# A change to a kernel

A Trainium2 kernel in raw Bass. Each change is traced through the code before it is run; then its result is given, and at the end why.

## The inputs

From the reference program:

~~~python
D_MODEL = 1024
BATCH = 1
SEQ = 512
DEPTH = 1
DEC_BATCH = 8
DEC_SEQ = 4
PAST_LEN = 512
PAGE_SIZE = 128
HEAD_DIM = 64
HEADS_PER_GROUP = 8
GROUP_WINDOWS = (128, 512, 2048)
GROUP_DILATIONS = (1, 4, 16)
N_GROUPS = 3
ATTN_HEADS = N_GROUPS * HEADS_PER_GROUP
ATTN_WIDTH = ATTN_HEADS * HEAD_DIM
ATTN_OUT_WIDTH = HEADS_PER_GROUP * HEAD_DIM
ROPE_THETA = 10000.0
CONV_DIM = D_MODEL
CONV_WIDTH = 31
N_BRANCHES = 2
IN_COLS = 3 * ATTN_WIDTH + 2 * CONV_DIM + N_BRANCHES * D_MODEL
PEER_HEADS = 8
N_KEYS = 128
N_EXPERTS = N_KEYS * N_KEYS
PEER_TOPK = 16
PEER_QDIM = 256
PEER_HALF = PEER_QDIM // 2
PEER_BLOCK = 256
RMS_EPS = 1e-6
LN_EPS = 1e-5
kernel_name = 'conformer_dilated_peer_hybrid_step'
F32 = jnp.float32
_drawn_inputs = setup_inputs
def setup_inputs(seed: int = 0) -> dict:
    key = jax.random.key(seed)
    ks = jax.random.split(key, 24)
    def nrm(k, shape, scale):
        return jax.random.normal(k, shape, F32) * scale
    lens = [min(w, PAST_LEN) for w in GROUP_WINDOWS]
    return {
        'x_prompt': nrm(ks[0], (BATCH, SEQ, D_MODEL), 1.0),
        'x_sample': nrm(ks[1], (DEC_BATCH, DEC_SEQ, D_MODEL), 1.0),
        'cache_kv_g1': nrm(ks[2], (DEPTH, DEC_BATCH, lens[0], 2, HEADS_PER_GROUP, HEAD_DIM), 1.0),
        'cache_kv_g2': nrm(ks[3], (DEPTH, DEC_BATCH, lens[1], 2, HEADS_PER_GROUP, HEAD_DIM), 1.0),
        'cache_kv_g3': nrm(ks[4], (DEPTH, DEC_BATCH, lens[2], 2, HEADS_PER_GROUP, HEAD_DIM), 1.0),
        'state_conv': nrm(ks[5], (DEPTH, DEC_BATCH, CONV_WIDTH - 1, CONV_DIM), 0.5),
        'norm1_w': 1.0 + nrm(ks[6], (DEPTH, D_MODEL), 0.02),
        'w_in': nrm(ks[7], (DEPTH, D_MODEL, IN_COLS), D_MODEL ** -0.5),
        'q_norm_w': 1.0 + nrm(ks[8], (DEPTH, HEAD_DIM), 0.02),
        'k_norm_w': 1.0 + nrm(ks[9], (DEPTH, HEAD_DIM), 0.02),
        'conv_w': nrm(ks[10], (DEPTH, CONV_WIDTH, CONV_DIM), CONV_WIDTH ** -0.5),
        'conv_b': nrm(ks[11], (DEPTH, CONV_DIM), 0.02),
        'conv_ln_g': 1.0 + nrm(ks[12], (DEPTH, CONV_DIM), 0.02),
        'conv_ln_b': nrm(ks[13], (DEPTH, CONV_DIM), 0.02),
        'w_conv_proj': nrm(ks[14], (DEPTH, CONV_DIM, D_MODEL), CONV_DIM ** -0.5),
        'w_attn_proj': nrm(ks[15], (DEPTH, ATTN_OUT_WIDTH, D_MODEL), ATTN_OUT_WIDTH ** -0.5),
        'w_out': nrm(ks[16], (DEPTH, D_MODEL, D_MODEL), D_MODEL ** -0.5),
        'norm2_w': 1.0 + nrm(ks[17], (DEPTH, D_MODEL), 0.02),
        'w_peer_q': nrm(ks[18], (DEPTH, D_MODEL, PEER_HEADS * PEER_QDIM), D_MODEL ** -0.5),
        'peer_sub_keys': nrm(ks[19], (DEPTH, PEER_HEADS, 2, N_KEYS, PEER_HALF), PEER_HALF ** -0.5),
        'expert_u': nrm(ks[20], (DEPTH, N_EXPERTS, D_MODEL), D_MODEL ** -0.5),
        'expert_v': nrm(ks[21], (DEPTH, N_EXPERTS, D_MODEL), PEER_HEADS ** -0.5),
    }
def setup_inputs(seed=0):
    import zlib
    import numpy as np
    out = dict(_drawn_inputs(seed))
    spreads = {}
    factors = {'q_norm_w': 19.938,
     'k_norm_w': 3.663,
     'conv_ln_g': 7.74,
     'conv_ln_b': 12.724,
     'norm2_w': 8.834}
    for name, (base, spread) in spreads.items():
        noise = np.random.default_rng([zlib.crc32(name.encode()), seed]).standard_normal(out[name].shape)
        drawn = base * np.exp(spread * noise) if base else spread * noise
        out[name] = __import__('jax').numpy.asarray(drawn.astype(out[name].dtype))
    for name, factor in factors.items():
        out[name] = (out[name] * factor).astype(out[name].dtype)
    return out
~~~

## The kernel

This version passes the check below. Parts that the changes do not touch are left out, as marked.

~~~python
from contextlib import ExitStack
import numpy as np
import concourse.bass as bass
from concourse import mybir
F32 = mybir.dt.float32
U32 = mybir.dt.uint32
ALU = mybir.AluOpType
ACT = mybir.ActivationFunctionType
AX = mybir.AxisListType.X
P = 128
D = 1024
DC = D // P
SEQ = 512
NT = SEQ // P
NB, NS = 8, 4
SMP = NB * NS
TOK = SEQ + SMP
PAST = 512
HD, HG, NG = 64, 8, 3
GW = HG * HD
AW = NG * GW
TAPS = 31
PAD = TAPS - 1
KEYS, TOPK, PH, HALF = 128, 16, 8, 128
# ... lines 25 to 28 left out
UPT = NT + 1
ACCW = HD + 2
C_ID, C_ONE, C_PREV, C_DIAG, C_STRIDE = 0, 128, 256, 384, 512
C_SELQ = 640
C_SELR = C_SELQ + 2 * SMP - 1
# ... lines 34 to 40 left out
def shape_constants():
# ... lines 42 to 58 left out
    half = HD // 2
    freq = (10000.0 ** (-np.arange(half, dtype=np.float64) / half)).astype(np.float32)
    m = np.arange(P)
    pos = [P * i + m for i in range(NT)] + [NT * m + i for i in range(NT)] + [PAST + m % NS]
    ang = (np.stack(pos).astype(np.float32)[:, :, None] * freq).astype(np.float64)
    trig = np.concatenate([np.cos(ang), -np.sin(ang), np.sin(ang)], axis=2).astype(np.float32)
    return c, np.ascontiguousarray(trig.transpose(1, 0, 2))
def tile_rows(i):
    return P if i < NT else SMP
# ... lines 68 to 75 stand in the diff
    NW = UNITS // UPT
    with ExitStack() as ctx:
        def sb(name, shape, dt=F32):
            return ctx.enter_context(nc.sbuf_tensor("f_" + name, shape, dt))
        def ps(name, shape):
            return ctx.enter_context(nc.psum_tensor("f_" + name, shape, F32))
        def sem(name):
            return ctx.enter_context(nc.semaphore("f_" + name))
        hT = sb("hT", [P, DC, TOK])
        wsb = sb("w", [P, 2, DC, 512])
# ... lines 86 to 97 left out
        qT = sb("qT", [P, 2, 4, SEQ])
        kT = sb("kT", [P, 2, 4, SEQ])
        vsb = sb("v", [P, 2, UPT, GW])
# ... lines 101 to 104 left out
        uT = sb("uT", [P, DC, PAD + SEQ])
        uS = sb("uS", [P, DC, NB, PAD + NS])
        sg = sb("sg", [P, 2, 512])
        gst = sb("gst", [P, 2, 512])
        vec = sb("vec", [P, DC, VEC])
        cw, cb, n1 = vec[:, :, 0:TAPS], vec[:, :, TAPS], vec[:, :, TAPS + 1]
        rows33 = gst[0:VEC, :, :].rearrange("p a b -> p (a b)")
# ... lines 112 to 129 left out
        chain = sem("chain")
        w_in = [sem("w_in0"), sem("w_in1")]
        z_ready = sem("z_ready")
# ... lines 133 to 151 left out
        sg_ready = sem("sg_ready")
        u_ready = sem("u_ready")
        g_ready = sem("g_ready")
        g_out = [sem("g_out0"), sem("g_out1")]
        cin_in = sem("cin_in")
# ... lines 157 to 191 stand in the diff
            return i == NT or (c == 1 and (g > 0 or i == NT - 1))
        def r_out_count(e):
            return 16 * sum(stored(qk_units[j]) for j in range(e % 3, e + 1, 3))
        def sub_batches(g, s):
            i, par = divmod(s, 2)
            heads = [par + 2 * j for j in range(4)]
            keys = [i - 1, i] if g == 0 and i else [i]
            return [(heads[:2], keys), (heads[2:], keys)] if g == 0 else [(heads, keys)]
# ... lines 200 to 210 stand in the diff
            eng.dma_start(xt[:, 0, :], a["x_prompt"][0, 0:P, :]).then_inc(x_in[0], 16)
            eng.dma_start(cst[:, :], a["consts"]).then_inc(small_in, 16)
            eng.dma_start(rows33[0:TAPS, :], a["conv_w"][0]).then_inc(small_in, 16)
            eng.dma_start(rows33[TAPS:TAPS + 1, :], a["conv_b"]).then_inc(small_in, 16)
            eng.dma_start(rows33[TAPS + 1:TAPS + 2, :], a["norm1_w"]).then_inc(small_in, 16)
            eng.dma_start(trig[:, :, :], trig_d).then_inc(small_in, 16)
            eng.dma_start(qkw[:, 0, :], a["q_norm_w"].to_broadcast([P, HD])).then_inc(small_in, 16)
            eng.dma_start(qkw[:, 1, :], a["k_norm_w"].to_broadcast([P, HD])).then_inc(small_in, 16)
            for i in range(1, UPT):
                if i >= 2:
                    eng.wait_ge(h_ready, i - 1)
                src = a["x_prompt"][0, P * i:P * (i + 1), :] if i < NT else a["x_sample"].rearrange("b s d -> (b s) d")
# ... lines 223 to 229 stand in the diff
                    eng.dma_start(wsb[:, m % 2, :, at:at + width], w_v[:, :, col:col + width]).then_inc(w_in[m % 2], 16)
        @block.gpsimd
        def _(eng):
            eng.memset(half_m[:, :], -0.5).then_inc(half_ready, 1)
            eng.memset(uT[:, :, 0:PAD], 0.0).then_inc(u_zero, 1)
# ... lines 235 to 239 left out
            for i in range(UPT):
                n = tile_rows(i)
                eng.wait_ge(sq_done, i + 1)
                eng.tensor_scalar(xss[0:n, 1:2], xss[0:n, 0:1], 1.0 / D, RMS_EPS, ALU.mult, ALU.add).then_inc(half_ready, 1)
                eng.wait_ge(half_ready, 2 + i)
                if i:
                    eng.wait_ge(h_ready, i)
                eng.tensor_tensor(xss[0:n, 2:3], xss[0:n, 1:2], half_m[0:n, 0:1], ALU.pow).then_inc(x_var, 1)
# ... lines 248 to 258 stand in the diff
                    eng.wait_ge(half_ready, own)
                    eng.tensor_tensor(ss[0:rows, 1, :], ss[0:rows, 1, :], half_m[0:rows, :], ALU.pow).then_inc(z_rstd, 1)
                    eng.wait_ge(z_rstd, e + 1)
                    if stored(n):
                        eng.wait_ge(r_ready, e + 1)
                        src = qkr[0:rows, e % 3, :]
                        if i < NT:
                            dst = a[f"kv{g}p"][0, 0].rearrange("t w h e -> t w (h e)")[:, 0, :]
                            dst = dst if g == 0 else order_view(dst, g, i)
                        elif c == 0:
                            dst = sc["q_smp"][g]
                        else:
# ... lines 271 to 277 stand in the diff
                        if i < NT:
                            dst = a[f"kv{g}p"][0, 0].rearrange("t w h e -> t w (h e)")[:, 1, :]
                            dst = dst if g == 0 else order_view(dst, g, i)
                        else:
                            dst = a[f"kv{g}s"][0].rearrange("b s w h e -> (b s) w (h e)")[:, 1, :]
                        eng.dma_start(dst, src).then_inc(v_out[g % 2], 16)
                    v += 1
                steps = attention_steps(n)
                if steps and steps[3] is not None:
                    g, s = steps[0], steps[3]
                    o = 8 * g + s
# ... lines 289 to 302 stand in the diff
                    eng.dma_start(a["conv_p"][0, 0], xt[0:PAD, 0, :]).then_inc(so_out[0], 16)
                else:
                    eng.dma_start(a["conv_s"][0, 4 * j - 4:4 * j].rearrange("b r d -> (b r) d"), xt[0:4 * PAD, j % 2, :]).then_inc(so_out[j % 2], 16)
            eng.wait_ge(so_out[0], 32)
            eng.wait_ge(so_out[1], 16)
            for j in range(2):
                eng.wait_ge(g_out[j], 16 * GLU // 2)
                eng.wait_ge(v_out[j], 16 * sum(2 if g == 0 else UPT for g in range(j, NG, 2)))
            for j in range(3):
                eng.wait_ge(r_out[j], r_out_count(len(qk_units) - 3 + j))
# ... lines 313 to 315 left out
        def _(eng):
# ... lines 317 to 329 left out
            for i in range(UPT):
                n = tile_rows(i)
# ... lines 332 to 336 left out
            eng.wait_ge(hT_ready, UPT)
            t = 0
            o = 0
            for n in range(UNITS):
                m, g, c, i = unit(n)
                if i == 0:
# ... lines 343 to 349 stand in the diff
                elif i < NT:
                    col = i * P
                    for k in range(DC):
                        mm = eng.matmul(z[:, :], wsb[:, m % 2, k, col:col + P], hT[:, k, 0:SEQ], start=(k == 0), stop=(k == DC - 1))
                else:
                    for j in range(4):
                        for k in range(DC):
                            mm = eng.matmul(z[:, SMP * j:SMP * (j + 1)], wsb[:, m % 2, k, P * j:P * (j + 1)], hT[:, k, SEQ:TOK],
                                            start=(k == 0), stop=(k == DC - 1))
                mm.then_inc(z_ready, 1)
                if n - 1 in tr_units:
                    e = qk_units.index(n - 1)
# ... lines 362 to 368 left out
                steps = attention_steps(n)
                if steps:
                    ga, s_, t_, o_ = steps
# ... lines 372 to 393 left out
                    if o_ is not None:
                        if o:
                            eng.wait_ge(st_ready, o)
                        eng.wait_ge(v_ready, UPT * (ga + 1))
                        for b, (heads, keys) in enumerate(sub_batches(ga, o_)):
# ... lines 399 to 401 left out
                            for j, h in enumerate(heads):
                                at = (b * len(heads) + j) * HD
                                for x, key in enumerate(keys):
                                    mm = eng.matmul(op[:, at:at + HD], pt[:, q % 4, (j * nk + x) * P:(j * nk + x + 1) * P],
# ... lines 406 to 410 left out
            for j in range(3):
# ... lines 412 to 414 left out
                for c in range(DC):
                    src = uT[:, c, SEQ:SEQ + PAD] if j == 0 else st4[:, c, 4 * j - 4:4 * j, :].rearrange("p b r -> p (b r)")
                    mm = eng.transpose(pp[0:w, c // 4, (c % 4) * P:(c % 4 + 1) * P], src, ident)
                mm.then_inc(so_ready, 1)
        @block.scalar
        def _(eng):
            for i in range(UPT):
                n = tile_rows(i)
                eng.wait_ge(x_in[i % 2], 16 * (i // 2 + 1))
                if i:
                    eng.wait_ge(h_ready, i)
                eng.activation(squares[0:n, :], xt[0:n, i % 2, :], ACT.Square, accum_out=xss[0:n, 0:1]).then_inc(sq_done, 1)
            t = e = 0
# ... lines 428 to 441 stand in the diff
                            eng.wait_ge(u_ready, 3 * k)
                        eng.activation(sg[:, i, :], zp[n % 2][:, :], ACT.Sigmoid).then_inc(z_free_a, 1)
                    elif i == NT:
# ... lines 445 to 452 stand in the diff
                        eng.wait_ge(g_out[k % 2], 16 * (k // 2))
                        eng.wait_ge(g_ready, k - 1)
                    eng.activation(gst[:, k % 2, 0:w], zp[n % 2][:, 0:w], ACT.Sigmoid).then_inc(g_ready, 1)
                    eng.wait_ge(g_ready, k + 1)
                    eng.sem_inc(z_free_a, 1)
                if n - 1 in tr_units:
                    gt, ct, it = unit(n - 1)[1:]
# ... lines 460 to 465 left out
                steps = attention_steps(n)
                if steps:
                    ga, s_, t_, o_ = steps
# ... lines 469 to 494 left out
        def _(eng):
            count = {"chain": 0}
            def link(ins):
                count["chain"] += 1
                ins.then_inc(chain, 1)
                eng.wait_ge(chain, count["chain"])
# ... lines 501 to 510 left out
            for j in range(2):
                eng.wait_ge(cp_ready, j + 1)
                for c2 in range(2):
                    src = pp[:, c2, :].rearrange("p (c x) -> p c x", c=4)[:, :, 0:4 * PAD]
                    for c in range(4):
                        ins = eng.tensor_copy(uS[:, 4 * c2 + c, 4 * j:4 * j + 4, 0:PAD], src[:, c, :].rearrange("p (b r) -> p b r", b=4))
# ... lines 517 to 527 left out
            for i in range(UPT):
                n = tile_rows(i)
# ... lines 530 to 534 left out
                at = P * i
                for b in range(2):
                    ins = eng.tensor_tensor(hT[:, 4 * b:4 * b + 4, at:at + n], pp[:, b, :].rearrange("p (c x) -> p c x", c=4)[:, :, 0:n],
                                            n1[:, 4 * b:4 * b + 4].unsqueeze(2).to_broadcast([P, 4, n]), ALU.mult)
                    if b:
# ... lines 540 to 552 stand in the diff
                    eng.wait_ge(z_rstd, e + 1)
                    fv += 1
                    signal(eng.tensor_tensor(qn[0:rows, :].rearrange("p (h d) -> p h d", h=HG), z[0:rows, :].rearrange("p (h d) -> p h d", h=HG),
                                             ss[0:rows, 1, :].unsqueeze(2).to_broadcast([rows, HG, HD]), ALU.mult), z_free_v, fv)
                    x = qn[0:rows, :].rearrange("p (h w d) -> p h w d", h=HG, w=2)
                    y = t2[0:rows, :].rearrange("p (h w d) -> p h w d", h=HG, w=2)
                    link(eng.tensor_tensor(t1[0:rows, :].rearrange("p (h d) -> p h d", h=HG), qn[0:rows, :].rearrange("p (h d) -> p h d", h=HG),
                                           rc[0:rows, c, table, :].unsqueeze(1).to_broadcast([rows, HG, HD]), ALU.mult))
                    for w in range(2):
                        link(eng.tensor_tensor(y[:, :, w, :], x[:, :, 1 - w, :],
                                               rs[0:rows, c, table, 32 * w:32 * w + 32].unsqueeze(1).to_broadcast([rows, HG, 32]), ALU.mult))
                    if e >= 3:
                        eng.wait_ge(tr_ready, sum(j in tr_units for j in qk_units[:e - 2]))
                        if r_out_count(e - 3):
# ... lines 567 to 573 stand in the diff
                    v += 1
                    ins = eng.tensor_copy(vsb[0:rows, g % 2, i, :], z[0:rows, :])
# ... lines 576 to 583 stand in the diff
                        u += 1
                        signal(eng.tensor_tensor(uT[:, ch, PAD:PAD + SEQ], z[:, :], sg[:, i - 2, :], ALU.mult), u_ready, u)
                        fv += 1
                        eng.sem_inc(z_free_v, 1)
                    elif i == NT:
                        eng.wait_ge(sg_ready, k + 1)
                        u += 1
                        for ch in range(2):
                            ins = eng.tensor_tensor(uS[:, 2 * k + ch, :, PAD:PAD + NS], z[:, (2 + ch) * SMP:(3 + ch) * SMP].rearrange("p (b s) -> p b s", b=NB),
                                                    sg[:, 0, ch * SMP:(ch + 1) * SMP].rearrange("p (b s) -> p b s", b=NB), ALU.mult)
                            if ch == 0:
                                link(ins)
# ... lines 596 to 601 stand in the diff
                    if s_ is not None:
                        for b, (heads, keys) in enumerate(sub_batches(ga, s_)):
                            q = sub_no[ga, s_, b]
                            so = 8 * ga + s_
                            nh, w = len(heads), P * len(keys)
# ... lines 607 to 613 left out
                            link(eng.scalar_tensor_tensor(out=sv, in0=ap_[q % 2][:, 0:nh * w].rearrange("p (h k) -> p h k", h=nh), scalar=QK_SCALE,
                                                          in1=mask.unsqueeze(1).to_broadcast([P, nh, w]), op0=ALU.mult, op1=ALU.add))
# ... lines 616 to 622 left out
                        o += 1
            eng.wait_ge(z_ready, UNITS)
            for c in range(DC):
                ins = eng.tensor_copy(st4[:, c, :, :], uS[:, c, :, NS:NS + PAD])
                if c == DC - 1:
# ... lines 628 to 649 stand in the diff
            return ctx.enter_context(nc.sbuf_tensor("s_" + name, shape, dt))
        def sem(name):
            return ctx.enter_context(nc.semaphore("s_" + name))
        k1 = sb("k1", [P, 2, GW])
        k2 = sb("k2", [P, 2, NS, GW])
# ... lines 655 to 665 left out
        S3 = sb("S3", [P, HG, NB])
# ... lines 667 to 682 left out
        chain = sem("chain")
# ... lines 684 to 694 left out
        def cache(g, b, w):
            rows = a[f"cache_kv_g{g + 1}"][0, b].rearrange("l w h e -> l w (h e)")[:, w, :]
            if g == 1:
                return rows.rearrange("(m r) x -> m r x", r=NS)
            if g == 2:
                return rows.rearrange("(m r) x -> m r x", r=16)[:, 0:NS, :]
            return rows
        block = ctx.enter_context(nc.Block())
        @block.sync
        def _(eng):
            for b in range(NB):
# ... lines 706 to 711 left out
                qrow = [sc["q_smp"][g][NS * b:NS * (b + 1), :] for g in range(NG)]
# ... lines 713 to 715 left out
            for b in range(NB):
# ... lines 717 to 724 left out
        def _(eng):
# ... lines 726 to 732 left out
            for g in range(NG):
                eng.dma_start(qn[:, g, :], sc["q_smp"][g]).then_inc(new_in, 16)
            for b in range(NB):
# ... lines 736 to 741 left out
            for b in range(NB):
# ... lines 743 to 751 left out
        def _(eng):
            count = [0]
            def link(ins):
                count[0] += 1
                ins.then_inc(chain, 1)
                eng.wait_ge(chain, count[0])
# ... lines 758 to 762 left out
            for b in range(NB):
# ... lines 764 to 766 left out
                link(eng.tensor_reduce(S[:, 0, :, NS * b:NS * (b + 1)].rearrange("p h s -> p s h"), by_head(pr1[:, 0, :, :]), AX, ALU.add))
                link(eng.tensor_tensor(pr3[:, 0, :], k3[:, s, :], q3[:, s, :], ALU.mult))
                link(eng.tensor_reduce(S3[:, :, b], pr3[:, 0, :].rearrange("p (h e) -> p h e", h=HG), AX, ALU.add))
                eng.wait_ge(pk_ready, b + 1)
                signal(eng.tensor_reduce(S[:, 1, :, NS * b:NS * (b + 1)].rearrange("p h s -> p s h"), by_head(pr2[:, s, :, :]), AX, ALU.add), k_used, b + 1)
            hb = [S[:, g, :, :].rearrange("p h (b s) -> p (h b) s", s=NS) for g in range(NG)]
            def rowmask(at, rows=HG * NB):
                return cst[:, at:at + NS].unsqueeze(1).to_broadcast([P, rows, NS])
            link(eng.scalar_tensor_tensor(out=hb[0], in0=hb[0], scalar=QK_SCALE, in1=rowmask(C_NEW1), op0=ALU.mult, op1=ALU.add))
            link(eng.tensor_scalar(S[:, 1, :, :], S[:, 1, :, :], QK_SCALE, None, ALU.mult))
            link(eng.tensor_tensor(hb[2], S3[:, :, :].rearrange("p h b -> p (h b)").unsqueeze(2).to_broadcast([P, HG * NB, NS]), rowmask(C_KEEP), ALU.mult))
            signal(eng.scalar_tensor_tensor(out=hb[2], in0=hb[2], scalar=QK_SCALE, in1=rowmask(C_DROP), op0=ALU.mult, op1=ALU.add), S_ready, 1)
# ... lines 779 to 781 left out
            link(eng.tensor_reduce(N[:, :, :], by_head(pn[:, :, :]), AX, ALU.add))
            link(eng.tensor_scalar(N[:, NS:6, :], N[:, NS:6, :], QK_SCALE, None, ALU.mult))
            link(eng.scalar_tensor_tensor(out=N[:, 0:NS, :], in0=N[:, 0:NS, :], scalar=QK_SCALE,
                                          in1=cst[0:SMP, C_BACK:C_BACK + NS].unsqueeze(2).to_broadcast([SMP, NS, HG]), op0=ALU.mult, op1=ALU.add))
# ... lines 786 to 796 left out
            link(eng.tensor_reduce(mx[:, :], R[:, :, :], AX, ALU.add))
            link(eng.tensor_reduce(den[:, 0, :], mx[:, :].rearrange("p (g h) -> p h g", g=NG), AX, ALU.add))
            link(eng.tensor_reduce(den[:, 1, :], N[:, :, :].rearrange("p d h -> p h d"), AX, ALU.add))
            link(eng.tensor_tensor(den[:, 0, :], den[:, 0, :], den[:, 1, :], ALU.add))
# ... lines 801 to 804 left out
            for b in range(NB):
# ... lines 806 to 809 left out
                link(eng.tensor_reduce(pw[:, s, :], PT[:, 2 * HG:3 * HG, NS * b:NS * (b + 1)], AX, ALU.add))
# ... lines 811 to 818 left out
            for d in range(1, 6):
                link(eng.tensor_tensor(pn[:, 0, :], pn[:, 0, :], pn[:, d, :], ALU.add))
            eng.wait_ge(v_sum, NB)
            link(eng.tensor_tensor(pn[:, 0, :], pn[:, 0, :], acc[0:SMP, :], ALU.add))
# ... lines 823 to 830 left out
        def _(eng):
# ... lines 832 to 839 left out
            for b in range(NB):
# ... lines 841 to 843 left out
                for t in range(NS):
                    at = C_SELQ + SMP - 1 - (NS * b + t)
                    for x, pr in enumerate((pr1, pr2)):
                        eng.matmul(acc[0:SMP, :], cst[:, at:at + SMP], pr[:, s, t, :], start=(b == 0 and t == 0 and x == 0), stop=False)
                at = C_SELR + (SMP - NS) - NS * b
                eng.matmul(acc[0:SMP, :], cst[:, at:at + SMP], pr3[:, s, :], start=False, stop=(b == NB - 1)).then_inc(v_sum, 1)
def mix(nc, a, sc, cst, yT, hs):
    HC = 2 * PH
    with ExitStack() as ctx:
        def sb(name, shape, dt=F32, c=ctx):
            return c.enter_context(nc.sbuf_tensor("m_" + name, shape, dt))
        def sem(name):
            return ctx.enter_context(nc.semaphore("m_" + name))
        wcp = sb("wcp", [P, DC, D])
        wap = sb("wap", [P, 4, D])
        wo = sb("wo", [P, DC, D])
# ... lines 860 to 862 left out
        cw = sb("cw", [P, NG, HG])
        ho = sb("ho", [P, GW])
        tmp = sb("tmp", [P, GW])
        hoT = sb("hoT", [P, 4, TOK])
        stat = sb("stat", [P, 2, TOK])
        sqy = sb("sqy", [P, 2, TOK])
        gt = sb("gt", [P, 2, 2, TOK])
        mT = sb("mT", [P, DC, TOK])
        vec = sb("vec", [P, 3, DC])
        x1 = sb("x1", [P, D])
        h2 = sb("h2", [P, D])
        rms = sb("rms", [P, 4])
        h2T = yT
        sk = sb("sk", [P, HC, HALF])
        skT = sb("skT", [P, HC, KEYS])
        qp = sb("qp", [P, 2, TOK])
        scs = sb("scs", [P, 2, UPT, KEYS])
        bank = [ctx.enter_context(nc.psum_tensor(f"m_b{i}", [P, 512], F32)) for i in range(8)]
        w_in = sem("w_in")
# ... lines 882 to 884 left out
        chain = sem("chain")
# ... lines 886 to 924 left out
        def _(eng):
            with nc.allow_non_contiguous_dma("short rows of small inputs"):
# ... lines 927 to 929 left out
            for i in range(NT):
                if i:
                    eng.wait_ge(ag_used, i)
                for g in range(NG):
                    eng.dma_start(ag[:, g, :, :].rearrange("p h w -> p (h w)"), sc["attn"][g][P * i:P * (i + 1), :]).then_inc(ag_in, 16)
                if i == 0:
                    eng.dma_start(wcp[:, :, :], a["w_conv_proj"][0].rearrange("(k p) c -> p k c", p=P)).then_inc(w_in, 16)
                    eng.dma_start(wap[:, :, :], a["w_attn_proj"][0].rearrange("(k p) c -> p k c", p=P)).then_inc(w_in, 16)
                    eng.dma_start(sk[:, :, :], a["peer_sub_keys"][0].rearrange("h t k c -> k (h t) c")).then_inc(sk_in, 16)
                    eng.dma_start(wo[:, :, :], a["w_out"][0].rearrange("(k p) c -> p k c", p=P)).then_inc(wo_in, 16)
            for c in range(DC):
                if c >= 2:
                    eng.wait_ge(mix_ready, c - 1)
                for w in range(2):
                    eng.dma_start(gt[:, c % 2, w, :], sc["gates"][DC * w + c]).then_inc(g_in[c % 2], 16)
            for i in range(UPT):
                n = tile_rows(i)
                if i:
                    eng.wait_ge(x1_out, 32 * i)
                src = a["x_prompt"][0, P * i:P * (i + 1), :] if i < NT else a["x_sample"].rearrange("b s d -> (b s) d")
                eng.dma_start(x1[0:n, :], src).then_inc(x_in, 16)
# ... lines 951 to 958 left out
        def _(eng):
# ... lines 960 to 962 left out
            eng.tensor_tensor(stat[:, 1, :], stat[:, 1, :], rms[:, 3:4].to_broadcast([P, TOK]), ALU.pow).then_inc(rstd_ready, 1)
            for i in range(UPT):
                n = tile_rows(i)
                eng.wait_ge(x1_sq, i + 1)
                eng.tensor_scalar(rms[0:n, 1:2], rms[0:n, 0:1], 1.0 / D, RMS_EPS, ALU.mult, ALU.add).then_inc(half_ready, 1)
# ... lines 968 to 970 left out
                at = P * i
                eng.dma_start(sc["x1"][at:at + n, :], x1[0:n, :]).then_inc(x1_out, 16)
                eng.wait_ge(h2T_ready, i + 1)
                eng.dma_start(sc["h2"][at:at + n, :], h2[0:n, :]).then_inc(x1_out, 16)
                eng.wait_ge(x1_out, 32 * (i + 1))
            for j in range(HC):
                eng.wait_ge(sc_ready, j + 1)
                for i in range(UPT):
                    n = tile_rows(i)
                    eng.dma_start(sc["scores"][P * i:P * i + n, KEYS * j:KEYS * (j + 1)], scs[0:n, j % 2, i, :]).then_inc(sc_out[j % 2], 16)
            for j in range(2):
                eng.wait_ge(sc_out[j], 16 * UPT * HC // 2)
        @block.tensor
        def _(eng):
            ident = cst[:, C_ID:C_ID + P]
            for i in range(UPT):
                n = tile_rows(i)
                src = ho if i < NT else hs
# ... lines 989 to 992 left out
                for c in range(4):
                    mm = eng.transpose(bank[0][:, P * c:P * c + n], src[0:n, P * c:P * (c + 1)], cst[0:n, C_ID:C_ID + n])
# ... lines 995 to 1001 left out
            for k in range(DC):
                eng.matmul(bank[2][:, :], ones, yT[:, k, 0:SEQ], start=(k == 0), stop=(k == DC - 1))
            for k in range(DC):
                mm = eng.matmul(bank[3][:, 0:SMP], ones, yT[:, k, SEQ:TOK], start=(k == 0), stop=(k == DC - 1))
            mm.then_inc(sum_ready, 1)
            eng.wait_ge(d_ready, 1)
            for k in range(DC):
                eng.wait_ge(sq_ready, k + 1)
                eng.matmul(bank[2][:, :], ones, sqy[:, k % 2, 0:SEQ], start=(k == 0), stop=(k == DC - 1))
                eng.matmul(bank[3][:, 0:SMP], ones, sqy[:, k % 2, SEQ:TOK], start=(k == 0), stop=(k == DC - 1)).then_inc(sq_used, 1)
            eng.wait_ge(w_in, 32)
            eng.wait_ge(hoT_ready, UPT)
            eng.wait_ge(skT_ready, 1)
            eng.wait_ge(var_ready, 1)
            for c in range(DC):
# ... lines 1017 to 1019 left out
                for k in range(4):
                    w = wap[:, k, P * c:P * (c + 1)]
                    eng.matmul(ba[:, :], w, hoT[:, k, 0:SEQ], start=(k == 0), stop=(k == 3))
                for k in range(4):
                    w = wap[:, k, P * c:P * (c + 1)]
                    eng.matmul(bs[:, SMP:2 * SMP], w, hoT[:, k, SEQ:TOK], start=(k == 0), stop=(k == 3))
                if c == 0:
                    eng.wait_ge(y_ready, DC)
                for k in range(DC):
                    eng.matmul(bc[:, :], wcp[:, k, P * c:P * (c + 1)], yT[:, k, 0:SEQ], start=(k == 0), stop=(k == DC - 1))
                for k in range(DC):
                    mm = eng.matmul(bs[:, 0:SMP], wcp[:, k, P * c:P * (c + 1)], yT[:, k, SEQ:TOK], start=(k == 0), stop=(k == DC - 1))
# ... lines 1032 to 1034 left out
            def out_proj(i):
                n = tile_rows(i)
# ... lines 1037 to 1043 left out
            for i in range(UPT):
                n = tile_rows(i)
                if i + 1 < UPT:
# ... lines 1047 to 1053 left out
            eng.wait_ge(h2T_ready, UPT)
            def query(j):
# ... lines 1056 to 1060 left out
                for k in range(DC):
                    eng.matmul(bm[:, :], wq[:, (j // 4) % 2, k, P * (j % 4):P * (j % 4 + 1)], h2T[:, k, 0:SEQ], start=(k == 0), stop=(k == DC - 1))
                for k in range(DC):
                    mm = eng.matmul(bs[:, 0:SMP], wq[:, (j // 4) % 2, k, P * (j % 4):P * (j % 4 + 1)], h2T[:, k, SEQ:TOK], start=(k == 0), stop=(k == DC - 1))
                mm.then_inc(q_ready, 1)
            query(0)
            for j in range(HC):
# ... lines 1068 to 1072 left out
                for i in range(UPT):
                    n = tile_rows(i)
# ... lines 1075 to 1078 left out
        def _(eng):
            for i in range(NT):
                eng.wait_ge(c_max, i + 1)
                eng.activation(cw[:, :, :], cw[:, :, :], ACT.Exp).then_inc(c_exp, 1)
            for k in range(DC):
# ... lines 1084 to 1086 left out
                eng.activation(sqy[:, k % 2, :], yT[:, k, :], ACT.Square).then_inc(sq_ready, 1)
            eng.wait_ge(vec_in, 48)
            for k in range(DC):
                eng.wait_ge(yn_ready, k + 1)
                eng.activation(yT[:, k, :], yT[:, k, :], ACT.Silu, scale=vec[:, 0, k:k + 1], bias=vec[:, 1, k:k + 1]).then_inc(y_ready, 1)
            for i in range(UPT):
                n = tile_rows(i)
# ... lines 1094 to 1098 left out
            for j in range(HC):
# ... lines 1100 to 1102 left out
                eng.activation(qp[:, j % 2, 0:SEQ], bank[2 * (j % 2)][:, :], ACT.Copy)
                eng.activation(qp[:, j % 2, SEQ:TOK], bank[2 * (j % 2) + 1][:, 0:SMP], ACT.Copy).then_inc(qs_ready, 1)
        @block.vector
        def _(eng):
            count = [0]
            def link(ins):
                count[0] += 1
                ins.then_inc(chain, 1)
                eng.wait_ge(chain, count[0])
# ... lines 1112 to 1114 left out
            for i in range(NT):
# ... lines 1116 to 1120 left out
                for g in range(NG):
                    ins = eng.tensor_tensor(cw[:, g, :], mxs[g], cg[:, 0, :], ALU.subtract)
# ... lines 1123 to 1127 left out
                for g in range(NG):
                    link(eng.tensor_tensor(cg[:, 1 + g, :], cw[:, g, :], dns[g], ALU.mult))
                link(eng.tensor_tensor(cg[:, 1, :], cg[:, 1, :], cg[:, 2, :], ALU.add))
                link(eng.tensor_tensor(cg[:, 1, :], cg[:, 1, :], cg[:, 3, :], ALU.add))
# ... lines 1132 to 1136 left out
                for g in range(NG):
                    link(eng.tensor_tensor(cg[:, 5 + g, :], cw[:, g, :], cg[:, 4, :], ALU.mult))
# ... lines 1139 to 1141 left out
                    if g:
                        ins = eng.tensor_tensor(ho[:, :], ho[:, :], tmp[:, :], ALU.add)
# ... lines 1144 to 1150 left out
            eng.wait_ge(hp_ready, UPT)
            signal(eng.tensor_copy(hoT[:, :, SEQ:TOK], bank[0][:, :].rearrange("p (c t) -> p c t", c=4)[:, :, 0:SMP]), hoT_ready, UPT)
# ... lines 1153 to 1160 left out
            link(eng.tensor_scalar(stat[:, 0, 0:SEQ], bank[2][:, :], 1.0 / D, None, ALU.mult))
            link(eng.tensor_scalar(stat[:, 0, SEQ:TOK], bank[3][:, 0:SMP], 1.0 / D, None, ALU.mult))
            for k in range(DC):
                eng.tensor_tensor(yT[:, k, :], yT[:, k, :], stat[:, 0, :], ALU.subtract).then_inc(d_ready, 1)
            eng.wait_ge(d_ready, DC)
            eng.wait_ge(sq_used, DC)
            link(eng.tensor_scalar(stat[:, 1, 0:SEQ], bank[2][:, :], 1.0 / D, LN_EPS, ALU.mult, ALU.add))
            signal(eng.tensor_scalar(stat[:, 1, SEQ:TOK], bank[3][:, 0:SMP], 1.0 / D, LN_EPS, ALU.mult, ALU.add), var_ready, 1)
            eng.wait_ge(rstd_ready, 1)
            for k in range(DC):
                eng.tensor_tensor(yT[:, k, :], yT[:, k, :], stat[:, 1, :], ALU.mult).then_inc(yn_ready, 1)
            for c in range(DC):
# ... lines 1173 to 1175 left out
                link(eng.tensor_tensor(gt[:, c % 2, 0, 0:SEQ], gt[:, c % 2, 0, 0:SEQ], bc[:, :], ALU.mult))
# ... lines 1177 to 1200 left out
            for j in range(HC):
                eng.wait_ge(s_ready, j + 1)
                if j >= 2:
                    eng.wait_ge(sc_out[j % 2], 16 * UPT * (j // 2))
                link(eng.tensor_copy(scs[:, j % 2, 0:NT, :], bank[4 + 2 * (j % 2)][:, :].rearrange("p (i k) -> p i k", i=NT)))
                signal(eng.tensor_copy(scs[0:SMP, j % 2, NT, :], bank[5 + 2 * (j % 2)][0:SMP, 0:KEYS]), sc_ready, j + 1)
def peer(nc, a, sc, cst):
# ... lines 1208 to 1211 left out
    with ExitStack() as ctx:
        def sb(name, shape, dt=F32):
            return ctx.enter_context(nc.sbuf_tensor("p_" + name, shape, dt))
        def sem(name):
            return ctx.enter_context(nc.semaphore("p_" + name))
# ... lines 1217 to 1252 left out
        chain = sem("chain")
# ... lines 1254 to 1269 left out
        def _(eng):
            for i in range(UPT):
                n, s, at = tile_rows(i), i % 2, P * i
                if i >= 2:
                    eng.wait_ge(idx_ready, PH * (i - 1))
                eng.dma_start(sco[0:n, s, :], sc["scores"][at:at + n, :]).then_inc(sc_in[s], 16)
                if i == 0:
                    eng.dma_start(w2[:, :], a["norm2_w"].to_broadcast([P, D])).then_inc(w2_in, 16)
# ... lines 1278 to 1281 left out
                if i < NT:
                    eng.dma_start(y[:, s, :], sc["x1"][at:at + n, :]).then_inc(y_in[s], 16)
                    eng.dma_start(h2[:, s, :], sc["h2"][at:at + n, :]).then_inc(y_in[s], 16)
                else:
                    eng.wait_ge(y4_zero, 1)
                    eng.dma_start(y[0:n, s, :], sc["x1"][at:at + n, :]).then_inc(y_in[s], 16)
                    for r in range(4):
                        eng.dma_start(h2[n * r:n * (r + 1), s, :], sc["h2"][at:at + n, :]).then_inc(y_in[s], 16)
            eng.wait_ge(idx_ready, PH * UPT)
            for r in range(4):
                for dst, src in ((idx4, idx), (gw4, gw)):
                    eng.dma_start(dst[SMP * r:SMP * (r + 1), :], src[0:SMP, NT % 2, 32 * r:32 * (r + 1)]).then_inc(quad_in, 16)
# ... lines 1294 to 1300 left out
        def _(eng):
            for t in range(STEPS):
# ... lines 1303 to 1312 left out
                col = idx[:, tile % 2, k:k + 1] if tile < NT else idx4[:, k:k + 1]
                eng.indirect_dma_start(ring[:, t % RING, :], None, a["expert_uv"], bass.IndirectOffsetOnAxis(col, 0)).then_inc(row_in[t % RING], 16)
# ... lines 1315 to 1336 left out
        def _(eng):
            count = [0]
            def link(ins):
                count[0] += 1
                ins.then_inc(chain, 1)
                eng.wait_ge(chain, count[0])
# ... lines 1343 to 1351 left out
            def retrieve(i, h):
# ... lines 1353 to 1355 left out
                for p in range(2):
                    at = (2 * h + p) * KEYS
# ... lines 1358 to 1381 left out
            def add_v(t):
# ... lines 1383 to 1386 left out
                eng.scalar_tensor_tensor(out=y[:, s, :], in0=ring[:, t % RING, D:2 * D], scalar=wgt[:, t % 4:t % 4 + 1], in1=y[:, s, :],
                                         op0=ALU.mult, op1=ALU.add).then_inc(v_used, 1)
# ... lines 1389 to 1391 left out
            for t in range(STEPS):
# ... lines 1393 to 1397 left out
                eng.tensor_tensor_reduce(u, u, h2[:, tile % 2, :], 1.0, 0.0, ALU.mult, ALU.add, dots[:, t % 4:t % 4 + 1]).then_inc(dot_ready, 1)
# ... lines 1399 to 1418 left out
def program(nc, a):
    def scratch(name, shape):
        return nc.dram_tensor("x_" + name, shape, F32, kind="Internal").ap()
    sc = {"attn": [scratch(f"attn{g}", [SEQ, HG * ACCW]) for g in range(NG)],
# ... lines 1423 to 1425 left out
    with ExitStack() as ctx:
        cst = ctx.enter_context(nc.sbuf_tensor("cst", [P, C_W], F32))
        with ExitStack() as inner:
            yT = inner.enter_context(nc.sbuf_tensor("yT", [P, DC, TOK], F32))
            hs = inner.enter_context(nc.sbuf_tensor("hs", [SMP, GW], F32))
# ... lines 1431 to 1446 left out
~~~

## The check

Each version is built for the chip and then run in the instruction-level simulator with its race detector on. The run must end, and the outputs must be finite and agree with the reference within bounds. A version can fail by a data race, a semaphore race, a deadlock, NaN or inf, wrong values, a read of memory that it has not written, or a refusal by the build. The simulator fills memory that was never written with NaN and refuses most reads of bytes that still belong to an earlier tile. The race detector takes semaphore waits and drains, with what follows from them, as order. Queue order serves between TensorE's matmuls and transposes, except in the row-tile case below; on another engine it does not order a compute instruction's write after an earlier compute instruction's read, whatever the distance. It also counts as data races, when nothing orders them, two engines on one PSUM bank and 32-partition quadrant, reads included; two matmuls from different row tiles of one tiling mode into one bank and quadrant; and two Pool instructions in which different Q7 cores both read or both write the same 16 partitions, the cores being counted from each operand's start partition. A wait on an engine's compute instruction covers its earlier compute instructions. Most reads of SBUF or PSUM bytes last written under another tensor's name are refused, padding included.

## Change 1, to the kernel above

~~~diff
--- before.py
+++ after.py
@@ -68,8 +68,9 @@
 def order_view(rows, g, i):
     return rows[P * i:P * (i + 1)] if g == 0 else rows.rearrange("(m r) x -> r m x", r=NT)[i]
 def front(nc, a, sc, cst, yT, trig_d):
+    GLU = 4 * UPT
     QKV = NG * 3 * UPT
-    GLU = 4 * UPT
+    Q0, G0 = GLU, GLU + QKV
     UNITS = QKV + 2 * GLU
     SMALL = 7
     VEC = TAPS + 2
@@ -157,35 +158,34 @@
         cp_ready = sem("cp_ready")
         cs_ready = sem("cs_ready")
         u_zero = sem("u_zero")
+        conv_done = sem("conv_done")
         so_ready = sem("so_ready")
         sc_ready = sem("sc_ready")
         so_out = [sem("so_out0"), sem("so_out1")]
         st4 = hT[:, :, 0:NB * PAD].rearrange("p c (b r) -> p c b r", b=NB)
         w_v = a["w_in"][0].rearrange("(k p) c -> p k c", p=P)
         def w_cols(m):
-            if m < 9:
-                g, c = divmod(m, 3)
+            if m < 4:
+                base = 3 * AW + 256 * m
+                return [(base + D, 256, 0), (base, 256, 256)]
+            if m < 13:
+                g, c = divmod(m - 4, 3)
                 return [(c * AW + g * GW, 512, 0)]
-            if m < 13:
-                base = 3 * AW + 256 * (m - 9)
-                return [(base + D, 256, 0), (base, 256, 256)]
             return [(3 * AW + 2 * D + 512 * (m - 13), 512, 0)]
         def w_count(m):
             return 16 * sum(len(w_cols(j)) for j in range(m % 2, m + 1, 2))
         def unit(n):
             m, i = divmod(n, UPT)
-            return m, m // 3, m % 3, i
+            return m, (m - 4) // 3, (m - 4) % 3, i
         def freed_by_scalar(n):
-            if n < QKV:
-                return False
-            if n < QKV + GLU:
-                return (n - QKV) % UPT in (0, 1)
-            return True
+            if n < Q0:
+                return n % UPT in (0, 1)
+            return n >= G0
         def wait_bank(eng, n):
             if n >= 2:
                 k = sum(freed_by_scalar(j) == freed_by_scalar(n - 2) for j in range(n - 1))
                 eng.wait_ge(z_free_a if freed_by_scalar(n - 2) else z_free_v, k)
-        qk_units = [n for n in range(QKV) if unit(n)[2] < 2]
+        qk_units = [n for n in range(Q0, G0) if unit(n)[2] < 2]
         tr_units = [n for n in qk_units if unit(n)[3] < NT]
         def stored(n):
             m, g, c, i = unit(n)
@@ -200,11 +200,15 @@
         subs = [(g, s, b) for g in range(NG) for s in range(8) for b in range(len(sub_batches(g, s)))]
         sub_no = {k: q for q, k in enumerate(subs)}
         def attention_steps(n):
-            g = n // 15 - 1
+            g = (n - Q0) // 15 - 1
             if g < 0 or g >= NG:
                 return None
-            s = n - 15 * (g + 1)
+            s = n - Q0 - 15 * (g + 1)
             return g, (s if s < 8 else None), (s - 1 if 1 <= s < 9 else None), (s - 2 if 2 <= s < 10 else None)
+        CONV = 2 * DC * TAPS
+        CONV_AT = [0 if n < 2 * UPT else min(CONV // 2, CONV * (n - 2 * UPT) // 70) if n < Q0 else CONV * (n - 2 * UPT) // 70
+                   for n in range(UNITS)]
+        CONV_AT = [min(x, CONV) for x in CONV_AT]
         block = ctx.enter_context(nc.Block())
         @block.sync
         def _(eng):
@@ -223,7 +227,8 @@
                 eng.dma_start(xt[0:tile_rows(i), i % 2, :], src).then_inc(x_in[i % 2], 16)
                 if i == 1:
                     for j in range(2):
-                        eng.dma_start(wsb[:, j, :, :], w_v[:, :, w_cols(j)[0][0]:w_cols(j)[0][0] + 512]).then_inc(w_in[j], 16)
+                        for col, width, at in w_cols(j):
+                            eng.dma_start(wsb[:, j, :, at:at + width], w_v[:, :, col:col + width]).then_inc(w_in[j], 16)
             for m in range(2, NW):
                 eng.wait_ge(z_ready, UPT * (m - 1))
                 for col, width, at in w_cols(m):
@@ -248,11 +253,19 @@
                 eng.wait_ge(x_var, i + 1)
             own = 1 + UPT
             e = v = 0
-            for n in range(QKV + 10):
-                if n < QKV:
-                    m, g, c, i = unit(n)
-                    rows = tile_rows(i)
-                if n < QKV and c < 2:
+            for n in range(Q0, UNITS):
+                m, g, c, i = unit(n)
+                rows = tile_rows(i)
+                if n >= G0:
+                    t = n - G0
+                    eng.wait_ge(g_ready, t + 1)
+                    gm = t // UPT
+                    if i < NT:
+                        eng.dma_start(sc["gates"][4 * gm + i][:, 0:SEQ], gst[:, t % 2, :]).then_inc(g_out[t % 2], 16)
+                    else:
+                        eng.dma_start(sc["gates"][4 * gm:4 * gm + 4][:, :, SEQ:TOK].rearrange("c p t -> p c t"),
+                                      gst[:, t % 2, 0:4 * SMP].rearrange("p (c t) -> p c t", c=4)).then_inc(g_out[t % 2], 16)
+                elif c < 2:
                     eng.wait_ge(z_ss, e + 1)
                     eng.tensor_scalar(ss[0:rows, 1, :], ss[0:rows, 0, :], 1.0 / HD, RMS_EPS, ALU.mult, ALU.add).then_inc(half_ready, 1)
                     own += 1
@@ -271,7 +284,7 @@
                             dst = a[f"kv{g}s"][0].rearrange("b s w h e -> (b s) w (h e)")[:, 0, :]
                         eng.dma_start(dst, src).then_inc(r_out[e % 3], 16)
                     e += 1
-                elif n < QKV:
+                else:
                     if g > 0 or i >= NT - 1:
                         eng.wait_ge(v_ready, v + 1)
                         src = vsb[0:rows, g % 2, i, :]
@@ -289,14 +302,6 @@
                     eng.wait_ge(st_ready, o + 1)
                     dst = order_view(sc["attn"][g][:, (s % 2) * 4 * ACCW:(s % 2 + 1) * 4 * ACCW], g, s // 2)
                     eng.dma_start(dst, st[:, o % 4, :, :].rearrange("p h w -> p (h w)")).then_inc(st_out[o % 4], 16)
-            for t in range(GLU):
-                eng.wait_ge(g_ready, t + 1)
-                m, i = divmod(t, UPT)
-                if i < NT:
-                    eng.dma_start(sc["gates"][4 * m + i][:, 0:SEQ], gst[:, t % 2, :]).then_inc(g_out[t % 2], 16)
-                else:
-                    eng.dma_start(sc["gates"][4 * m:4 * m + 4][:, :, SEQ:TOK].rearrange("c p t -> p c t"),
-                                  gst[:, t % 2, 0:4 * SMP].rearrange("p (c t) -> p c t", c=4)).then_inc(g_out[t % 2], 16)
             for j in range(3):
                 eng.wait_ge(sc_ready, 2 * j + 2)
                 if j == 0:
@@ -343,7 +348,7 @@
                     eng.wait_ge(w_in[m % 2], w_count(m))
                 wait_bank(eng, n)
                 z = zp[n % 2]
-                if n < QKV:
+                if Q0 <= n < G0:
                     for k in range(DC):
                         tok = hT[:, k, SEQ:TOK] if i == NT else hT[:, k, P * i:P * (i + 1)] if g == 0 else hT[:, k, i:SEQ:NT]
                         mm = eng.matmul(z[0:tile_rows(i), :], tok, wsb[:, m % 2, k, :], start=(k == 0), stop=(k == DC - 1))
@@ -428,14 +433,14 @@
             for n in range(UNITS):
                 m, g, c, i = unit(n)
                 rows = tile_rows(i)
-                if n < QKV and c < 2:
+                if Q0 <= n < G0 and c < 2:
                     eng.wait_ge(z_ready, n + 1)
                     if e:
                         eng.wait_ge(z_ss, e)
                     eng.activation(sq[0:rows, :], zp[n % 2][0:rows, :], ACT.Square).then_inc(z_sq, 1)
                     e += 1
-                elif QKV <= n < QKV + GLU:
-                    k = (n - QKV) // UPT
+                elif n < Q0:
+                    k = n // UPT
                     if i < 2:
                         eng.wait_ge(z_ready, n + 1)
                         if k:
@@ -445,8 +450,8 @@
                         eng.wait_ge(z_ready, n + 1)
                         eng.wait_ge(u_ready, 3 * k + 2)
                         eng.activation(sg[:, 0, 0:2 * SMP], zp[n % 2][:, 0:2 * SMP], ACT.Sigmoid).then_inc(sg_ready, 1)
-                elif n >= QKV + GLU:
-                    k = n - QKV - GLU
+                elif n >= G0:
+                    k = n - G0
                     w = 512 if i < NT else 4 * SMP
                     eng.wait_ge(z_ready, n + 1)
                     if k >= 2:
@@ -540,13 +545,32 @@
                         signal(ins, hT_ready, i + 1)
                     else:
                         link(ins)
+            done = [0]
+            def conv_upto(last):
+                for step in range(done[0], last):
+                    half, rest = divmod(step, 8 * TAPS)
+                    tap, (c, smp) = rest // 8, divmod(rest % 8, 2)
+                    c += 4 * half
+                    if smp:
+                        out, src = yT[:, c, SEQ:TOK].rearrange("p (b s) -> p b s", b=NB), uS[:, c, :, tap:tap + NS]
+                    else:
+                        out, src = yT[:, c, 0:SEQ], uT[:, c, tap:tap + SEQ]
+                    if tap:
+                        eng.wait_ge(conv_done, step - 7)
+                        ins = eng.scalar_tensor_tensor(out=out, in0=src, scalar=cw[:, c, tap:tap + 1], in1=out, op0=ALU.mult, op1=ALU.add)
+                    else:
+                        ins = eng.tensor_scalar(out, src, cw[:, c, 0:1], cb[:, c:c + 1], ALU.mult, ALU.add)
+                    ins.then_inc(conv_done, 1)
+                done[0] = max(done[0], last)
+            eng.wait_ge(u_zero, 1)
             e = v = u = o = fv = 0
-            for n in range(QKV + GLU):
+            for n in range(UNITS):
                 m, g, c, i = unit(n)
                 rows = tile_rows(i)
                 z = zp[n % 2]
-                eng.wait_ge(z_ready, n + 1)
-                if n < QKV and c < 2:
+                if n < G0:
+                    eng.wait_ge(z_ready, n + 1)
+                if Q0 <= n < G0 and c < 2:
                     table = 8 if i == NT else i if g == 0 else NT + i
                     eng.wait_ge(z_sq, e + 1)
                     signal(eng.tensor_reduce(ss[0:rows, 0, :], sq[0:rows, :].rearrange("p (h d) -> p h d", h=HG), AX, ALU.add), z_ss, e + 1)
@@ -567,7 +591,7 @@
                             eng.wait_ge(r_out[e % 3], r_out_count(e - 3))
                     e += 1
                     signal(eng.tensor_tensor(qkr[0:rows, (e - 1) % 3, :], t1[0:rows, :], t2[0:rows, :], ALU.add), r_ready, e)
-                elif n < QKV:
+                elif Q0 <= n < G0:
                     if g >= 2:
                         eng.wait_ge(o_ready, 8 * (g - 1))
                         eng.wait_ge(v_out[g % 2], 16 * 2)
@@ -576,8 +600,8 @@
                     signal(ins, v_ready, v)
                     fv += 1
                     eng.sem_inc(z_free_v, 1)
-                else:
-                    k = (n - QKV) // UPT
+                elif n < Q0:
+                    k = n // UPT
                     if i in (2, 3):
                         ch = 2 * k + i - 2
                         eng.wait_ge(z_free_a, 2 * k + i - 1)
@@ -596,6 +620,7 @@
                         signal(ins, u_ready, u)
                         fv += 1
                         eng.sem_inc(z_free_v, 1)
+                conv_upto(CONV_AT[n])
                 steps = attention_steps(n)
                 if steps:
                     ga, s_, t_, o_ = steps
@@ -628,22 +653,7 @@
                     signal(ins, u_ready, u + 1)
                 else:
                     link(ins)
-            eng.wait_ge(u_zero, 1)
-            base = count["chain"]
-            steps = 0
-            for c0 in range(0, DC, 4):
-                for tap in range(TAPS):
-                    for c in range(c0, c0 + 4):
-                        for out, src in ((yT[:, c, 0:SEQ], uT[:, c, tap:tap + SEQ]),
-                                         (yT[:, c, SEQ:TOK].rearrange("p (b s) -> p b s", b=NB), uS[:, c, :, tap:tap + NS])):
-                            if tap:
-                                eng.wait_ge(chain, base + steps - 7)
-                                ins = eng.scalar_tensor_tensor(out=out, in0=src, scalar=cw[:, c, tap:tap + 1], in1=out, op0=ALU.mult, op1=ALU.add)
-                            else:
-                                ins = eng.tensor_scalar(out, src, cw[:, c, 0:1], cb[:, c:c + 1], ALU.mult, ALU.add)
-                            ins.then_inc(chain, 1)
-                            steps += 1
-            eng.wait_ge(chain, base + steps)
+            eng.wait_ge(conv_done, CONV)
 def sample_attention(nc, a, sc, cst, hs):
     with ExitStack() as ctx:
         def sb(name, shape, dt=F32):
~~~

### Trace

1. The hunks, in order:
 - Constants: `GLU` moves up; `Q0`, `G0` are added.
 - Semaphore `conv_done` is new. `w_cols`, `unit`, `freed_by_scalar`, `qk_units` are re-based to GLU, then QKV, then gates.
 - `attention_steps` shifts by Q0; `CONV`, `CONV_AT` are added.
 - Sync: the first two weight loads go through `w_cols`, touching `wsb` and `w_in`.
 - Pool: its loop runs from Q0 to UNITS, with gate stores (`gst`, `g_out`) inside it; the later gate loop is removed.
 - Tensor and scalar: branch guards over `zp`, `sg`, `gst`.
 - Vector: `conv_upto` writes `yT` from `uT`, `uS`; the `u_zero` wait moves earlier; the loop runs to UNITS with no `z_ready` wait for gates; the old tail convolution goes and a `conv_done` wait replaces it.

2. Sizes. UPT = 5, GLU = 20, QKV = 45, so Q0 = 20, G0 = 65, UNITS = 85, NW = 17. Blocks m = 0..3 are GLU, 4..12 QKV, 13..16 gates. At m = 4 `divmod(0, 3)` gives g = 0, c = 0; at m = 12, g = 2, c = 2. Gate columns use `m - 13`. `unit(0)` gives g = -2, but g and c are used only behind `Q0 <= n < G0` or through `qk_units`. The mapping is consistent.

3. Weights. Can a wait be met by half a load? For m = 0 two DMAs each add 16, and `w_count(0)` = 32. At m = 2 the target is 64, and at m = 4 it is 32+32+16 = 80. Loads for m >= 2 follow `eng.wait_ge(z_ready, UPT * (m - 1))`, so m = 2 starts after units 0..4 are done, whose matmuls had already waited for 32. Every target is the full total of the DMAs issued up to then on that parity. The two column pieces cover 0..255 and 256..511 of the slot, so no byte is missing. Closed.

4. Bank release. Units 0,1,5,6,10,11,15,16 and 65.. are freed by scalar; all others by vector.
 - n = 2: unit 0, `z_free_a` >= 1, from the Sigmoid's own increment.
 - n = 20: unit 18, vector count 3*3+2 = 11. Vector adds one per unit at i = 2, 3, 4, so unit 18 is its 11th release.
 - n = 22: unit 20, target 13. Vector leaves GLU with `fv` = 12, and the first q unit signals 13.
 - n = 67: unit 65, `z_free_a` 9; eight came from GLU, and the ninth is the gate's `sem_inc` after `eng.wait_ge(g_ready, k + 1)`.
 Vector's `wait_ge(z_free_a, 2 * k + i - 1)` asks 1 at unit 2, 2 at unit 3 and 8 at unit 18; no earlier release inflates that count. Every count matches.

5. Two engines on one `zp` bank in GLU. At i < 2 only scalar reads it. At i = 2, 3 only vector reads. At i = 4 scalar reads, and vector follows on `eng.wait_ge(sg_ready, k + 1)`. `sg` reuse is held by `u_ready`: unit 4 waits 3*0+2 = 2, and unit 5 waits 3. In QKV the vector waits `z_sq` before it reads z in q and k units. No pair meets in a bank.

6. Convolution schedule. CONV = 2*8*31 = 496. `CONV_AT` is 0 through n = 10, then 7 at n = 11, 63 at n = 19, 70 at n = 20, 248 at n = 45, 496 at n = 80 and after. The function runs range(done, last), so each step runs once and all are issued by n = 80.
 Does it read channels not yet made? Steps 0..247 use c = 0..3, written by blocks k = 0, 1, in units 0..9; the first step is at n = 11. Steps 248 and up use c = 4..7, whose last write is unit 19, while step 248 is first issued at n = 46. Writes are followed by `signal(..., u_ready, u)`, whose body is left out. If it only increments, is the read ordered? The intervening waits on the vector's own later completions cover earlier work: `link(ins)` at unit 9 comes after channel 3's prompt write. The last sample piece at unit 9 is covered if `signal` waits, and its use before `eng.sem_inc(z_free_v, 1)`, which needs the completed PSUM read, requires it to wait. Likewise unit 19 precedes many `link` calls. Closed.

7. Padding. `uT[:, :, 0:PAD]` comes from Pool's memset, and `eng.wait_ge(u_zero, 1)` now precedes the loop. Pool's memset has no dependency on vector, so no cycle. `uS` padding is copied by vector ahead of the loop, and `vec` is built during setup; the links and waits through GLU cover those writes.

8. Accumulation order. Each half runs eight outputs per tap: four channels by prompt and sample. Step 8 updates step 0's output and waits `conv_done` >= 1; step 247 waits 240, covering step 239; step 256 waits 249, covering step 248. One vector instruction increments per step, so a count names a prefix. Step 248 is tap 0 again, with c + 4. The arithmetic order per element is that of the old tail, and no other engine increments `conv_done`. The final wait is 496. The instructions keep the old legal shapes, with per-partition fp32 scalars from SBUF. Closed.

9. `yT` is now written during projection and attention. Does another printed line use those bytes then? `yT` is an outer tensor, and no printed line of `front` aliases it. Several scratch allocations are left out, so an alias in them cannot be checked; the printed views lie in `hT` (`st4`), `gst` (`rows33`) and `vec` (`cw`, `cb`, `n1`). `st4` is still written only after `eng.wait_ge(z_ready, UNITS)`.

10. Missing `z_ready` for gates in vector. Attention of group 2 now falls at n = 65..74. Was that wait guarding score buffers? The dropped wait covered tensor work up to unit n's projection. At n <= 72 vector must still consume `ap_`, whose score matmul is issued by tensor after that projection; the wait for it lies in left-out lines, and it covers at least as much. At n = 73, 74 vector's attention work only drains outputs made by still later matmuls. The PE completes matmuls in program order, as the Trainium skill's TensorE page says, so nothing is lost. Vector reads no gate `zp`.

11. Pool deadlock. Scalar gate k = 2 (n = 67) waits `g_out[0]` >= 16, the store made by Pool at n = 65. Pool at n = 67 stores gate t = 2, then waits `st_ready` 17 for o = 16, which vector makes at n = 67. Scalar k = 5 (n = 70) waits `g_out[1]` >= 32, Pool's t = 3 at n = 68, after `st_ready` 17 only. `st` is four deep: o = 20 at n = 71 needs Pool's n = 67 store. Each dependency points to an equal or earlier unit, and scalar issues its gate before its attention at the same unit. At n = 75 `steps` holds None at index 3; at n = 80 it is None. All 20 gate stores are issued, and `wait_ge(g_out[j], 16 * GLU // 2)` asks 160 for ten per slot. No cycle.

12. Attention rings. Group 0 runs at n = 35..44, group 1 at 50..59, group 2 at 65..74, while V of group 2 starts at n = 60 and waits `o_ready` 8. The distances between QKV units and attention are the old ones, so q, k and v slot reuse is unchanged. The tail's `u_ready` target still follows u = 12.

13. The riskiest new access is the convolution reading `uT` and `uS` while later GLU blocks still write them. `c += 4 * half` with `CONV_AT` keeps the channels apart, and the `conv_done` wait at `step - 7` orders the sums. Release counts, weight counts and Pool's interleaving also close. What remains is a possible alias of `yT` in left-out lines. The forecast is a pass.

Verdict before the run: it passes the check (chance of passing: 84 in 100).

### Result

The version passed the check.

## Why change 1 passed

A near version deadlocked:

~~~text
DeadlockException: Deadlock detected!
simulate(): machine quiescent with 5 timeline(s) still parked — deadlock:
  Core 0: ACT waits for PL, PL waits for DVE, DVE waits for PE, PE waits for ACT.
  Core 0: ACT is stuck at I-2581 (EventSemaphore, just before kernel.py:460): f_g_out0 (Sem141) is 0 and must be >= 16. PL I-393 (DMACopy, kernel.py:301) would add 16, but comes 7 instructions after I-379, where PL is stuck; 9 more instructions would add to it.
[cut]
~~~

From that version to this one:

~~~diff
--- before.py
+++ after.py
@@ -254,9 +254,17 @@
             own = 1 + UPT
             e = v = 0
-            for n in range(Q0, G0 + 10):
-                if n < G0:
-                    m, g, c, i = unit(n)
-                    rows = tile_rows(i)
-                if n < G0 and c < 2:
+            for n in range(Q0, UNITS):
+                m, g, c, i = unit(n)
+                rows = tile_rows(i)
+                if n >= G0:
+                    t = n - G0
+                    eng.wait_ge(g_ready, t + 1)
+                    gm = t // UPT
+                    if i < NT:
+                        eng.dma_start(sc["gates"][4 * gm + i][:, 0:SEQ], gst[:, t % 2, :]).then_inc(g_out[t % 2], 16)
+                    else:
+                        eng.dma_start(sc["gates"][4 * gm:4 * gm + 4][:, :, SEQ:TOK].rearrange("c p t -> p c t"),
+                                      gst[:, t % 2, 0:4 * SMP].rearrange("p (c t) -> p c t", c=4)).then_inc(g_out[t % 2], 16)
+                elif c < 2:
                     eng.wait_ge(z_ss, e + 1)
                     eng.tensor_scalar(ss[0:rows, 1, :], ss[0:rows, 0, :], 1.0 / HD, RMS_EPS, ALU.mult, ALU.add).then_inc(half_ready, 1)
@@ -277,5 +285,5 @@
                         eng.dma_start(dst, src).then_inc(r_out[e % 3], 16)
                     e += 1
-                elif n < G0:
+                else:
                     if g > 0 or i >= NT - 1:
                         eng.wait_ge(v_ready, v + 1)
@@ -295,12 +303,4 @@
                     dst = order_view(sc["attn"][g][:, (s % 2) * 4 * ACCW:(s % 2 + 1) * 4 * ACCW], g, s // 2)
                     eng.dma_start(dst, st[:, o % 4, :, :].rearrange("p h w -> p (h w)")).then_inc(st_out[o % 4], 16)
-            for t in range(GLU):
-                eng.wait_ge(g_ready, t + 1)
-                m, i = divmod(t, UPT)
-                if i < NT:
-                    eng.dma_start(sc["gates"][4 * m + i][:, 0:SEQ], gst[:, t % 2, :]).then_inc(g_out[t % 2], 16)
-                else:
-                    eng.dma_start(sc["gates"][4 * m:4 * m + 4][:, :, SEQ:TOK].rearrange("c p t -> p c t"),
-                                  gst[:, t % 2, 0:4 * SMP].rearrange("p (c t) -> p c t", c=4)).then_inc(g_out[t % 2], 16)
             for j in range(3):
                 eng.wait_ge(sc_ready, 2 * j + 2)
~~~

The easiest place to break is Pool's queue, one in-order stream holding both attention stores and gate stores. Group 2's attention now runs at n = 65..74, alongside the first gates. Scalar at gate k = 2 (n = 67) waits `g_out[k % 2]` for 16, and issues that gate before its own attention work at n = 67. So the store of gate 0 must stand in Pool's queue ahead of any store that needs that attention work.

The line that keeps it right is `for n in range(Q0, UNITS)` with the branch `if n >= G0`: gate t is stored at n = G0 + t, before the attention store of the same trip. Gates 0 and 1 precede every group 2 attention store, the first of which is at n = 67.

The near version put all gate stores after a loop to `G0 + 10`. Its message shows ACT with `f_g_out0` at 0, needing 16, and I-393, which would add it, behind I-379, where PL is stuck. The part of the message shown does not name I-379's wait. With eight attention stores from o = 16 and I-393 coming 7 instructions after I-379, it is likely `st_ready` for o = 17, whose chain through DVE and PE returns to ACT. The rule, from code and message: a blocked wait holds back every later instruction on that queue.

On a chip. No chip run of this version is shown, and a pass in the simulator leaves that open.

The trace in hindsight. The forecast was right. Step 11 decided it: it ran scalar's waits at k = 2 and k = 5 against Pool's trips n = 65, 67 and 68, and found every dependency at an equal or earlier unit. This is the cycle that the near version closes. Step 6 inferred that the left-out `signal` waits. Steps 7, 9 and 10 rest partly on left-out setup, allocation and score-wait lines. The pass settles those doubts for the simulator, the `yT` alias among them. Step 13 ranked the convolution above the Pool queue, where the near version broke; its closing of both holds.

To carry over. When phases are reordered so that two producers' stores share one in-order queue, walk that queue trip by trip: each store that frees a buffer must precede any wait that depends on work which the engine waiting for that buffer issues after its own wait for it.
